# A change to a kernel

A Trainium2 kernel in raw Bass. Each change is traced through the code before it is run; then its result is given, and at the end why.

## The inputs

From the reference program:

~~~python
D_MODEL = 1024
BATCH = 1
SEQ = 512
DEPTH = 2
GRID_W = 64
CTX_LEN = 256
N_EVEN = (DEPTH + 1) // 2
N_ODD = DEPTH // 2
N_MOD = 6
ATT_WIDTH = D_MODEL // 2
HY_WIDTH = D_MODEL - ATT_WIDTH
ATT_V_DIM = 128
ATT_HEADS = ATT_WIDTH // ATT_V_DIM
ATT_QK_DIM = ATT_V_DIM // 2
Q_COLS = ATT_HEADS * 2 * ATT_QK_DIM
K_COLS = ATT_HEADS * 2 * ATT_QK_DIM
V_COLS = ATT_HEADS * ATT_V_DIM
KV_START = Q_COLS
HY_START = Q_COLS + K_COLS + V_COLS
HY_COLS = 3 * HY_WIDTH
IN_COLS = HY_START + HY_COLS
Q_BLOCK = 128
ROPE_BASE = 10000.0
HY_POS_EMB = 33
HY_FILTER_HIDDEN = 64
HY_SHORT_CONV = 3
HY_DECAY_TARGET = 1e-2
HY_FAST_DECAY_PCT = 0.3
HY_SLOW_DECAY_PCT = 1.5
HY_FILTER_STD = 0.005
POOL_WINDOWS = (2, 4, 8, 16)
POOL_GROUPS = len(POOL_WINDOWS)
POOL_GROUP_DIM = D_MODEL // POOL_GROUPS
D_FF = 4 * D_MODEL
NORM_EPS = 1e-6
SUBLN_EPS = 1e-5
LRU_WIDTH = D_MODEL
LRU_BLOCKS = 8
LRU_BLOCK_W = LRU_WIDTH // LRU_BLOCKS
CONV_W = 4
LRU_C = 8.0
MLA_HEADS = 8
QK_NOPE = 128
QK_ROPE = 64
def setup_inputs(seed=0):
    out = dict(first_inputs(seed))
    for name, value in second_inputs(seed + 1).items():
        if name != "x":
            out[name + "_2"] = value
    return out
def setup_inputs(seed=0):
    import zlib
    import numpy as np
    out = dict(_drawn_inputs(seed))
    spreads = {}
    factors = {'norm1_g': 3.292,
     'mix_b_out': 6.543,
     'lam_q1': 7.462,
     'lam_k1': 3.005,
     'lam_q2': 8.0,
     'lam_k2': 6.724,
     'subln_g': 5.003,
     'hy_conv_b': 8.0,
     'hy_pos_b1': 8.0,
     'hy_freq1': 8.0,
     'hy_pos_b2': 7.807,
     'hy_freq2': 8.0,
     'pool_scale': 4.847,
     'conv_b_2': 4.994,
     'lru_ba_2': 47.095,
     'lru_bx_2': 21.934,
     'q_norm_g_2': 8.0,
     'kv_norm_g_2': 8.0,
     'final_norm_g_2': 26.456}
    for name, (base, spread) in spreads.items():
        noise = np.random.default_rng([zlib.crc32(name.encode()), seed]).standard_normal(out[name].shape)
        drawn = base * np.exp(spread * noise) if base else spread * noise
        out[name] = jnp.asarray(drawn.astype(out[name].dtype))
    for name, factor in factors.items():
        out[name] = (out[name] * factor).astype(out[name].dtype)
    return out
~~~

## The kernel

This version passes the check below. Parts that the changes do not touch are left out, as marked.

~~~python
import math
import numpy as np
import concourse.bass as bass
from concourse import mybir
D, T, C = 1024, 512, 256
P = 128
KD = D // P
FF = 4 * D
F2 = -(-8 * D // (3 * 256)) * 256
SLOT = 2048
RING = 3
ADA_COLS = 384
ADA_N = 6 * D // ADA_COLS
ADA_DEEP = 4
CTX_ADA_N = -(-2 * D // ADA_COLS)
# ... lines 16 to 59 left out
        self.cols = {}
def make_stages():
# ... lines 62 to 71 left out
    for (i, s), count in zip(((0, 0), (0, 1), (1, 0), (1, 1), (2, 0), (2, 1)) + tuple((3, s) for s in range(5)),
                             (1, 1, 1, 1, 4, 4, 2, 2, 2, 1, 1)):
# ... lines 74 to 78 left out
    for n, first in enumerate((5, 9, 18)):
# ... lines 80 to 86 left out
        for (st, s), (after, t) in zip(section, section[1:]):
            full = tuple(n for layer, c, n, half in st.ada.get(s, ()) if half)
            if full:
                after.cols[t] = full
        assert not halves and not section[-1][0].ada.get(section[-1][1])
# ... lines 92 to 97 left out
class Signal:
    def __init__(self, nc, ctx, name, step=1):
        self.sem = ctx.enter_context(nc.semaphore(name))
        self.step, self.raised, self.seen = step, 0, {}
    def next(self, me, n=1):
        self.seen[me.name] = self.seen.get(me.name, 0) + n
        return self.seen[me.name] * self.step
class Engine:
# ... lines 106 to 108 left out
    def count(self, ins, sig):
        sig.raised += 1
        self.last = (sig, sig.raised)
        return ins
    def own(self):
        sig, n = self.last
        return sig.sem, n * sig.step
def build(nc, a, out):
# ... lines 117 to 121 left out
    with ctx:
        base0 = (nc.sbuf_base + 31) // 32 * 32
        total = (nc.sbuf_bytes_remaining - 64) // 4
        ctx.enter_context(nc.sbuf_tensor("slab", [P, total], f32))
        cursor = [base0]
        def place(name, shape, dt=f32, at=None):
            size = 4 * int(np.prod(shape[1:]))
            where = cursor[0] if at is None else at
            if at is None:
                cursor[0] += (size + 31) // 32 * 32
# ... lines 132 to 138 stand in the diff
        raw_at = cursor[0]
        raw = place("w_raw", [P, RING, SLOT])
        wl = place("w_lo", [P, RING, SLOT], f32r, at=raw_at)
        wh = place("w_hi", [P, RING, SLOT], f32r)
        small_at = cursor[0]
        small = place("small", [P, 8, T])
        big_at = cursor[0]
        big = place("big", [P, 32, T])
        ada_at = cursor[0]
        ada_w = place("ada_w", [P, 2, 4 * ADA_COLS])
        extra = place("extra", [P, 6, T], at=ada_at)
        staging = place("staging", [P, 2, T])
        rstd = place("rstd", [P, T])
        sq = place("squares", [P, 2, T])
        t1 = place("t1", [P, T])
        ones = place("ones", [P, P])
        ident = place("ident", [P, P])
        causal = place("causal", [P, P])
        acc = place("ada_acc", [P, ADA_COLS])
        vec = place("vec", [P, VEC_N])
        mods = place("mods", [P, 2, 48])
        modc = place("mods_ctx", [P, 3 * CTX_ADA_N])
        sc = place("sig_c", [P, 16])
        sc2 = place("silu_c", [P, 8, 2])
        gain = place("gain", [P, 8])
        gainc = place("gain_ctx", [P, 8])
        decay4 = place("lru_decay", [P, 16])
        cols = place("cols", [P, 32])
        sp = place("softplus", [P, 3, 16])
        shift_acc = place("shift_acc", [P, 2 * P])
        shift_out = place("shift_out", [P, 2])
        warm = place("warm", [P, 1])
        eps12 = place("eps12", [P, 1])
        eps_ones = place("eps_ones", [P, P])
        hid_h = place("hidden_hi", [P, 16, T], f32r, at=big_at)
        hid_l = place("hidden_lo", [P, 16, T], f32r, at=big_at + 4 * 16 * T)
        ch = place("ctx_hi", [P, KD, C], f32r, at=small_at)
        cz = place("ctx_mod", [P, KD, C], at=small_at + 4 * KD * C)
        cl = place("ctx_lo", [P, KD, C], f32r, at=small_at + 4 * KD * C)
        lamp, eps6, eps5, lame, neglam, postg = (cols[:, 0:2], cols[:, 2:3], cols[:, 3:4], cols[:, 4:6],
                                                 cols[:, 6:7], cols[:, 7:8])
        fb = cols[:, 8:10]
        sums, rsum = cols[:, 16:20], cols[:, 20:24]
        negmax = cols[:, 12:16]
        rowmax = cols[:, 24:28]
        ps = ctx.enter_context(nc.psum_tensor("psum", [P, 8, T], f32))
        def B(i, n=T):
            return ps[:, i, 0:n]
# ... lines 187 to 189 left out
        def S(name, step=1):
            if name not in signals:
                signals[name] = Signal(nc, ctx, name, step)
            return signals[name]
        def L(name):
            return S(name, 16)
        w_loaded = [L("w_loaded%d" % r) for r in range(RING)]
# ... lines 197 to 199 left out
        def acc_of(n):
            return sq[:, 0, 0:ADA_COLS] if n < LATE_N and n % 2 else acc[:, :]
        def ada_place(n):
            return (0, CTX_ADA_N + n) if n < LATE_N else ((n - LATE_N) // ADA_N + 1, (n - LATE_N) % ADA_N)
        slot_done = S("slot_done")
        evacuated = S("evacuated")
# ... lines 206 to 211 stand in the diff
        ada_read, ada_stored = S("ada_read"), S("ada_stored")
        mixed, mlp1, mlp2 = stages[0:5], stages[5:9], stages[9:13]
        apart = (0, 1)
        hybrid = [stages[13:22], stages[22:31]]
        sites = [Site(n, *x) for n, x in enumerate((
            (mlp1[0], (0, 24), True), (mlp2[0], (1, 24), False),
# ... lines 218 to 225 left out
        def unscaled(site):
            return (alone_h, alone_l) if site.apart else (xh, xl)
# ... lines 228 to 237 left out
        exp_rows = (big[:, 30, :], big[:, 31, :], sq[:, 0, :])
# ... lines 239 to 251 left out
        def _(eng):
            me = engines["sync"]
            me.e = eng
            def load(dst, src, sig):
                me.count(eng.dma_start(dst, src).then_inc(L(sig).sem, 16), L(sig))
            def load_first_ada(n):
                b = n % ADA_DEEP
                if n >= ADA_DEEP:
                    eng.wait_ge(ada_cols.sem, n - ADA_DEEP + 1)
                for half in range(2):
                    eng.dma_start(first_w[:, b, half, :], a["ada0"][2 * n + half]).then_inc(first_loaded[b].sem, 16)
# ... lines 263 to 266 left out
            def load_slot(st, s):
# ... lines 268 to 270 left out
                eng.dma_start(raw[:, g % RING, 0:st.floats], a["w%d" % st.index][s]).then_inc(w_loaded[g % RING].sem, 16)
                if g >= 2:
                    before, b = slots[g - 2]
                    for layer, c, n, half in before.ada.get(b, []):
                        load_ada(layer, c, n, half)
            def load_stage(st, first=0):
# ... lines 277 to 288 stand in the diff
                load_first_ada(n)
            load_slot(mixed[0], 1)
# ... lines 291 to 297 stand in the diff
                load_stage(st)
            load_slot(mixed[4], 0)
            load_slot(mixed[4], 1)
            eng.wait_ge(S("head1").sem, HEADS1)
            load(big[:, 0:4, :], a["dft_cos"].rearrange("(k p) t -> p k t", p=P), "dft_loaded")
            load(big[:, 4:8, :], a["dft_sin"].rearrange("(k p) t -> p k t", p=P), "dft_loaded")
            load(small[0:33, 6, 0:64], a["pos_w1"], "filter_loaded")
            load(extra[0:33, 0, :], a["pos_z"], "filter_loaded")
            load(small[0:64, 6, 64:128], a["pos_w2"], "filter_loaded")
            load(small[0:64, 4:6, :], a["pos_w3"].rearrange("p (a n) -> p a n", a=2), "filter_loaded")
            load(small[:, 0:4, :], a["decay"].rearrange("(k p) t -> p k t", p=P), "filter_loaded")
            eng.wait_ge(S("taps").sem, 4)
            load(small[:, 4:8, :], a["dft_sin_back"].rearrange("(k p) t -> p k t", p=P), "dft_back_loaded")
# ... lines 311 to 315 left out
            load(small[:, 4, :].bitcast(i32), a["pos2"], "pos2_loaded")
# ... lines 317 to 321 left out
            load(big[:, 8:12, :], a["pool_inv"].rearrange("g p t -> p g t"), "pool_loaded")
            load(big[:, 12:16, :], a["pool_w"].rearrange("p (a n) -> p a n", a=4), "pool_loaded")
            for st in mlp2:
                load_stage(st, 2 if st is mlp2[0] else 0)
            for l in range(2):
# ... lines 327 to 329 left out
                load(small[:, 0:4, :], a["lru_w"][l].rearrange("p (a n) -> p a n", a=4), "lru_loaded")
# ... lines 331 to 334 left out
                for pair in range(HEADS2 // 2):
                    if pair:
                        eng.wait_ge(S("proj_out").sem, 9 * (4 * l + pair))
                    load(w_q, a["w_uq"][l, pair].rearrange("k p n -> p k n"), "proj_loaded")
                    load(w_k, a["w_ukv"][l, pair, :, 0:256], "proj_loaded")
                    load(w_v, a["w_ukv"][l, pair, :, 256:512], "proj_loaded")
# ... lines 341 to 345 left out
            for k in range(KD):
                eng.wait_ge(S("out_ready").sem, k + 1)
                load(out[k * P:(k + 1) * P, :], h[:, k, :], "stored")
            eng.wait_ge(L("stored").sem, 16 * (KD))
        @block.tensor
        def _(eng):
            me = engines["tensor"]
            me.e = eng
            mm = nc.tensor.matmul
# ... lines 355 to 362 left out
            def three(o, w_h, w_l, x_h, x_l, first, last):
                mm(o, w_h, x_h, start=first, stop=False)
                mm(o, w_h, x_l, start=False, stop=False)
                return mm(o, w_l, x_h, start=False, stop=last)
            def slot(st, s, x_h, x_l, wait_k=None, x_read=None):
# ... lines 368 to 372 left out
                if st.name == "v":
                    for o in range(KEYS1 // P):
                        dst = ps[:, 2 * r + (0, 1, 4)[o // 2], (o % 2) * 256:(o % 2) * 256 + 256]
# ... lines 376 to 380 left out
                else:
                    for k in range(st.kt):
                        if wait_k:
                            wait_k(k)
                        for m in range(st.mt):
# ... lines 386 to 388 left out
                            if st.name == "k":
                                ins = three(B(4 + 2 * r + m, C), wh[:, b, w], wl[:, b, w], ch[:, k, :], cl[:, k, :], *ends)
# ... lines 391 to 399 left out
                    ada_column(n)
            def ada_column(n):
                for j in range(3):
                    at = 3 * (n % 2) + j
                    ins = mm(ps[:, 7, at:at + 1], acc_of(n)[:, j * P:(j + 1) * P], ones[:, 0:1],
                             start=True, stop=True)
# ... lines 406 to 418 stand in the diff
                    mm(B(6), ones[:], t1[:], start=True, stop=False)
                    mm(B(6), eps_ones[:], first_sum, start=False, stop=True)
                    ins = mm(B(5), ones[:], first_sum, start=True, stop=True)
                else:
                    ins = mm(B(6), ones[:], t1[:], start=True, stop=True)
                me.count(ins.then_inc(S("ssq_ready").sem, 1), S("ssq_ready"))
            def shift_columns(site):
                eng.wait_ge(S("shift_summed").sem, site.index + 1)
                for o in range(2):
                    ins = mm(ps[:, 4, o:o + 1], shift_acc[:, o * P:(o + 1) * P], ones[:, 0:1], start=True, stop=True)
                ins.then_inc(S("shift_cols").sem, 1)
            def products(st, x_h, x_l, first_waits=True):
                site = site_of.get(st.slot0)
                for s in range(st.slots):
# ... lines 433 to 439 left out
                    else:
                        slot(st, s, x_h, x_l, next_k if s == bool(site) and first_waits else None)
                    ada_columns(st.cols.get(s, ()))
            def mlp(section):
                for n, st in enumerate(section):
                    if st.kt == KD:
# ... lines 446 to 466 stand in the diff
            products(mixed[3], xh, xl, False)
            def scores1(n):
                hd, q = steps1[n]
                for c in range(2):
                    eng.wait_ge(S("exp1").sem, max(0, 2 * (n - 1) + c + 1))
                    r = slice(64 * c, 64 * c + 64)
                    mm(ps[:, 2 * c, :], big[r, hd, q * P:(q + 1) * P], KT1[r, hd, 0:T], start=True, stop=True)
# ... lines 474 to 480 stand in the diff
                for j in range(KEYS1 // P):
                    ins = mm(B(6), big[:, 10 + j, hd * P:(hd + 1) * P], small[:, j, :], start=j == 0, stop=j == 5)
                me.count(ins.then_inc(S("values1").sem, 1), S("values1"))
            def osum1():
                eng.wait_ge(S("osq1").sem, S("osq1").next(me))
                me.count(mm(B(7), ones[:], sq[:, 0, :], start=True, stop=True).then_inc(S("osum1").sem, 1), S("osum1"))
            scores1(0)
            for n, (hd, q) in enumerate(steps1):
# ... lines 489 to 496 left out
                for j in range(KEYS1 // P):
                    ins = nc.tensor.transpose(ps[:, 4 + j // 4, (j % 4) * P:(j % 4 + 1) * P],
                                              rows1(n)[:, j * P:(j + 1) * P], ident[:])
# ... lines 500 to 502 left out
            eng.wait_ge(L("filter_loaded").sem, L("filter_loaded").next(me, 5))
            eng.wait_ge(S("head1").sem, HEADS1)
            me.count(mm(ps[0:64, 0, :], small[0:33, 6, 0:64], extra[0:33, 0, :], start=True, stop=True).then_inc(S("pos_out").sem, 1), S("pos_out"))
            eng.wait_ge(S("sines").sem, S("sines").next(me))
            me.count(mm(ps[0:64, 1, :], small[0:64, 6, 64:128], extra[0:64, 1, :], start=True, stop=True).then_inc(S("pos_out").sem, 1), S("pos_out"))
            eng.wait_ge(S("sines").sem, S("sines").next(me))
            for t in range(4):
                eng.wait_ge(S("taps_used").sem, max(0, t - 1))
                for half in range(2):
                    ins = mm(B(2 + 2 * (t % 2) + half), extra[0:64, 2, t * P:(t + 1) * P], small[0:64, 4 + half, :],
                             start=True, stop=True)
                me.count(ins.then_inc(S("taps").sem, 1), S("taps"))
            for j in range(4):
                eng.wait_ge(S("u_turned").sem, max(0, j - 1))
                for t in range(4):
                    ins = nc.tensor.transpose(ps[:, 6 + j % 2, t * P:(t + 1) * P], big[:, 20 + j, t * P:(t + 1) * P], ident[:])
                me.count(ins.then_inc(S("u_turns").sem, 1), S("u_turns"))
            eng.wait_ge(L("dft_loaded").sem, L("dft_loaded").next(me, 2))
            eng.wait_ge(S("taps_used").sem, 4)
            eng.wait_ge(S("u_turned").sem, 4)
            for t in range(4):
                ins = mm(ps[0:1, 6, :], big[:, 4 + t, 0:1], big[:, 8 + t, :], start=t == 0, stop=t == 3)
            me.count(ins.then_inc(S("nyquist").sem, 1), S("nyquist"))
            for n in range(16):
                which, part, f = n // 8, n // 4 % 2, n % 4
                eng.wait_ge(S("spectrum_out").sem, max(0, n - 3))
                for t in range(4):
                    src = small[:, t, :] if which else big[:, 8 + 4 * part + t, :]
                    ins = mm(B(n % 4), big[:, 4 * part + t, f * P:(f + 1) * P], src, start=t == 0, stop=t == 3)
                me.count(ins.then_inc(S("spectrum").sem, 1), S("spectrum"))
            eng.wait_ge(L("dft_back_loaded").sem, L("dft_back_loaded").next(me))
# ... lines 534 to 543 left out
            eng.wait_ge(L("pool_loaded").sem, L("pool_loaded").next(me, 2))
            for n in range(KD):
# ... lines 546 to 548 left out
                for k in range(2):
                    at = (2 * g + k) * 256 + m * P
# ... lines 551 to 554 left out
            for l in range(2):
                products(hybrid[l][0], xh, xl)
                eng.wait_ge(L("lru_loaded").sem, L("lru_loaded").next(me))
                gates = [(st, s) for st in hybrid[l][1:4] for s in range(st.slots)]
                for n, (st, s) in enumerate(gates):
                    if n < KD:
# ... lines 561 to 565 left out
                        mm(B(bank + 1), LRU_W[:, 8 + t, :], big[:, t, :], start=True, stop=True).then_inc(S("gates_out").sem, 1)
                    if n == KD:
# ... lines 568 to 570 left out
                        mm(B(5), ones[:], latent2, start=True, stop=True).then_inc(S("latents_summed").sem, 1)
# ... lines 572 to 574 left out
                def proj2(pair, o):
                    if o == 0:
                        eng.wait_ge(L("proj_loaded").sem, L("proj_loaded").next(me, 3))
# ... lines 578 to 590 left out
                def scores2(i):
# ... lines 592 to 599 left out
                    mm(dst, qk[hd][:, q * P:keys], qk[3 + hd][:, 0:keys], start=True, stop=False)
                    mm(dst, qk[2][rows, q * P:keys], big[rows, 27, 0:keys], start=False, stop=True).then_inc(S("scores2").sem, 1)
                def values2(hd):
# ... lines 603 to 607 left out
                    for j in range(4):
                        ins = mm(ps[:, 7, j * P:T], v2[:, j, hd % 2 * P:(hd % 2 + 1) * P], extra[:, j, j * P:T],
# ... lines 610 to 616 left out
                for i in range(steps2):
# ... lines 618 to 620 left out
                    if pair + 1 < HEADS2 // 2:
                        for o in ahead.get(i % 8, ()):
# ... lines 623 to 628 left out
                    for j in range(q + 1):
                        ins = nc.tensor.transpose(ps[:, 5 + n % 2, j * P:(j + 1) * P],
                                                  exp_rows[n % 3][:, j * P:(j + 1) * P], ident[:])
                    ins.then_inc(S("turns2").sem, 1)
                values2(HEADS2 - 1)
                products(hybrid[l][4], xh, xl)
                mlp(hybrid[l][5:])
            row_sums()
        @block.scalar
        def _(eng):
            me = engines["scalar"]
# ... lines 640 to 656 stand in the diff
                eng.wait_ge(*me.own())
            def norm_his(outs, tiles):
                for o, x in zip(outs, tiles):
                    eng.wait_ge(S("y_ready").sem, S("y_ready").next(me))
                    me.count(act(o, x, ACT.Copy).then_inc(S("hi_ready").sem, 1), S("hi_ready"))
                    eng.wait_ge(*me.own())
            def ready_root():
                act(warm[:], eps12[:], ACT.Sqrt)
            def tile_part(m, site=None):
                before = sum_added.seen.get("scalar", 0)
                if site is merged:
                    if m:
                        eng.wait_ge(sum_added.sem, before + 2 * m - 2)
                    act(sq[:, 0, :] if m else first_sum, h[:, m, :], ACT.Square)
                    act(sq[:, 1, :] if m else t1[:], h[:, m, :], ACT.Square,
                        scale=V("final_g", m)).then_inc(part_squared.sem, 1)
                else:
                    if m >= 3:
                        eng.wait_ge(sum_added.sem, before + m - 2)
                    act(sq[:, m % 2, :] if m else t1[:], h[:, m, :], ACT.Square).then_inc(part_squared.sem, 1)
# ... lines 677 to 680 left out
            def root(site=None):
                eng.wait_ge(S("root_used").sem, S("root_ready").raised)
                eng.wait_ge(S("ssq_ready").sem, S("ssq_ready").next(me))
# ... lines 684 to 687 left out
            def scaled_his(site):
# ... lines 689 to 691 left out
                for k in range(KD):
# ... lines 693 to 699 left out
                    me.count(act(xh[:, k, :], sq[:, k % 2, :], ACT.Identity, bias=shift[:, k:k + 1]).then_inc(S("hi_ready").sem, 1), S("hi_ready"))
# ... lines 701 to 724 left out
            def lru_in(s, o, r, dst):
                if s == 0:
                    return act(dst, sq[:, o, :], ACT.Identity, bias=shift_out[:, o:o + 1])
                return act(dst, B(2 * r + o), ACT.Copy)
            def angle_sine(st, s):
                if st is mlp1[1] and s in (2, 4):
                    eng.wait_ge(S("angles2").sem, S("angles2").next(me))
                    at = small[:, 5 if s == 2 else 6, :]
                    me.count(act(at, at, ACT.Sin).then_inc(S("sines2").sem, 1), S("sines2"))
            def mlp(section, site=None):
                for st in section:
                    if st is section[-1]:
                        ready_root()
                    for s in range(st.slots):
# ... lines 739 to 744 left out
                        elif st.name == "up":
                            if g not in site_of:
                                eng.wait_ge(slot_done.sem, g + 1)
                            for o in range(2):
                                q = st.staged0 + 2 * s + o
                                eng.wait_ge(staging_used.sem, q - 1)
                                if g in site_of:
                                    ins = act(staging[:, q % 2, :], sq[:, o, :], ACT.Relu, bias=shift_out[:, o:o + 1])
# ... lines 753 to 756 left out
                                act(hid_h[:, 2 * s + o, :], staging[:, q % 2, :], ACT.Square).then_inc(hid_hi_ready.sem, 1)
                        elif st.name == "gateup":
                            if g in site_of:
                                ins = act(staging[:, s % 2, :], sq[:, 0, :], ACT.Silu, bias=shift_out[:, 0:1])
# ... lines 761 to 766 left out
            eng.wait_ge(L("vec_loaded").sem, L("vec_loaded").next(me))
            act(sc[:, 0:8], V("c", 0, 8), ACT.Sigmoid)
            me.count(act(sc[:, 8:16], V("c_ctx", 0, 8), ACT.Sigmoid).then_inc(S("sig_c").sem, 1), S("sig_c"))
            eng.wait_ge(*me.own())
            eng.wait_ge(S("consts_ready").sem, S("consts_ready").next(me))
            eng.wait_ge(S("sp_abs").sem, S("sp_abs").next(me))
# ... lines 773 to 779 stand in the diff
            norm_root([ctx_in[:, k, :] for k in range(KD)], C, D, eps6, {0: "ctx_loaded"})
            split_hi(0)
            norm_his([xh[:, k, :] for k in range(KD)], [xz[:, k, :] for k in range(KD)])
            split_hi(1)
            norm_his([ch[:, k, :] for k in range(KD)], [cz[:, k, :] for k in range(KD)])
            ident_f = ACT.Identity
            stage(mixed[0], lambda s, o, r, dst: act(dst, B(2 * r + o), ident_f, bias=V("mix_b_in", 2 * s + o)))
            stage(mixed[1], lambda s, o, r, dst: act(
                dst[:, 0:T if o < 2 else C], B(2 * r + o) if o < 2 else B(4 + 2 * r + o - 2, C), ident_f,
                bias=V("mix_b_in", 4 + 2 * s + o % 2)))
            stage(mixed[2], lambda s, o, r, dst: act(
                dst[:, 0:256], ps[:, 2 * r + (0, 1, 4)[o // 2], (o % 2) * 256:(o % 2) * 256 + 256], ACT.Copy))
            stage(mixed[3], lambda s, o, r, dst: act(dst, B(2 * r + o), ident_f, bias=V("mix_b_in", 12 + 2 * s + o)))
            def exps1(n):
                for c in range(2):
# ... lines 795 to 801 left out
                    me.count(act(dst, ps[:, 2 * c:2 * c + 2, :].rearrange("p a t -> p (a t)")[:, 0:KEYS1],
                                         ACT.Exp, bias=negmax[:, 2 * (n % 2) + c:2 * (n % 2) + c + 1], scale=64 ** -0.5,
                                         accum_out=sums[:, 2 * (n % 2) + c:2 * (n % 2) + c + 1]).then_inc(S("exp1").sem, 1), S("exp1"))
                    eng.wait_ge(*me.own())
            def osq1(hd):
                eng.wait_ge(S("values1").sem, hd + 1)
                me.count(act(sq[:, 0, :], B(6), ACT.Square).then_inc(S("osq1").sem, 1), S("osq1"))
# ... lines 809 to 815 left out
            for n, (hd, q) in enumerate(steps1):
# ... lines 817 to 821 left out
                me.count(act(small[:, 0:6, q * P:(q + 1) * P],
                                        ps[:, 4:6, :].rearrange("p a t -> p (a t)")[:, 0:KEYS1].rearrange("p (j t) -> p j t", t=P),
# ... lines 824 to 842 left out
            me.count(act(sq[0:1, 0, :], ps[0:1, 6, :], ACT.Copy, scale=V("dft_scale", p=1)).then_inc(S("nyquist_read").sem, 1), S("nyquist_read"))
# ... lines 844 to 871 left out
            for l in range(2):
# ... lines 873 to 889 left out
                def latent_squares():
# ... lines 891 to 893 left out
                    act(latent2, big[:, 26, :], ACT.Square).then_inc(S("latents_squared").sem, 1)
# ... lines 895 to 926 left out
                def exps2(n):
# ... lines 928 to 931 left out
                    act(exp_rows[c][:, 0:keys], B(2 + c, keys), ACT.Exp, bias=negmax[:, c:c + 1], scale=192 ** -0.5,
# ... lines 933 to 937 left out
                for i in range(steps2):
                    n, pair, q = n0 + i, i // 8, i % 4
                    if pair + 1 < HEADS2 // 2:
                        for o in ahead.get(i % 8, ()):
# ... lines 942 to 958 left out
        @block.vector
        def _(eng):
            me = engines["vector"]
            me.e = eng
            v = nc.vector
            def inverse_root(n=T):
# ... lines 965 to 970 stand in the diff
                    me.count(v.tensor_tensor(o, x, rstd[:, 0:n], ALU.mult).then_inc(me.done.sem, 1), me.done)
                eng.wait_ge(*me.own())
                root_free()
            def modulated(tiles, g, shift, x_h, x_l):
                def low(k):
                    eng.wait_ge(S("hi_ready").sem, S("hi_ready").next(me))
                    me.count(v.tensor_tensor(x_l[k], tiles[k], x_h[k].bitcast(f32), ALU.subtract).then_inc(x_ready.sem, 1), x_ready)
                    eng.wait_ge(*me.own())
                for k, x in enumerate(tiles):
# ... lines 980 to 983 left out
                low(len(tiles) - 1)
            def split_norm(tiles, n, g, shift, x_h, x_l):
                inverse_root(n)
                def los(k):
                    eng.wait_ge(S("hi_ready").sem, S("hi_ready").next(me))
                    me.count(v.scalar_tensor_tensor(x_l[k], sq[:, k % 2, 0:n], shift[:, k:k + 1],
                                                          x_h[k].bitcast(f32), ALU.add, ALU.subtract).then_inc(x_ready.sem, 1), x_ready)
                    eng.wait_ge(*me.own())
                for k, x in enumerate(tiles):
                    ins = v.scalar_tensor_tensor(sq[:, k % 2, 0:n], x, g[:, k:k + 1], rstd[:, 0:n], ALU.mult, ALU.mult)
# ... lines 994 to 997 left out
                los(len(tiles) - 1)
            def part_sum(m, site=None):
                eng.wait_ge(part_squared.sem, part_squared.next(me))
                if m and site is merged:
                    me.count(v.tensor_tensor(first_sum, first_sum, sq[:, 0, :], ALU.add).then_inc(sum_added.sem, 1), sum_added)
                    eng.wait_ge(*me.own())
                    me.count(v.tensor_tensor(t1[:], t1[:], sq[:, 1, :], ALU.add).then_inc(sum_added.sem, 1), sum_added)
                    eng.wait_ge(*me.own())
                elif m:
                    me.count(v.tensor_tensor(t1[:], t1[:], sq[:, m % 2, :], ALU.add).then_inc(sum_added.sem, 1), sum_added)
# ... lines 1008 to 1027 left out
            def scale_tiles(site):
# ... lines 1029 to 1031 left out
                me.count(v.tensor_copy(shift_out[:], ps[:, 4, 0:2]).then_inc(me.done.sem, 1), me.done)
# ... lines 1033 to 1035 left out
                for o in range(2):
                    me.count(v.tensor_tensor(sq[:, o, :], B(2 * (site.g0 % 2) + o), rstd[:], ALU.mult).then_inc(scaled.sem, 1), scaled)
                    eng.wait_ge(*me.own())
                root_free()
            def root_free():
                me.count(v.tensor_copy(cols[:, 31:32], cols[:, 30:31]).then_inc(S("root_used").sem, 1), S("root_used"))
# ... lines 1042 to 1047 left out
            def rope(dst, src, cos, sin, free=None):
                me.count(v.stream_shuffle(t1[:], src, [(j + 16) % 32 for j in range(32)]).then_inc(me.done.sem, 1), me.done)
                eng.wait_ge(*me.own())
                me.count(v.tensor_tensor(sq[:, 1, :], src, cos, ALU.mult).then_inc(me.done.sem, 1), me.done)
# ... lines 1052 to 1056 left out
            def reduce_angle(dst, x, turn, scratch, p=P):
                me.count(v.tensor_scalar(scratch, x, 1.0 / (2 * math.pi), float(turn), ALU.mult, ALU.add).then_inc(me.done.sem, 1), me.done)
# ... lines 1059 to 1069 left out
                if turn:
                    me.count(v.tensor_scalar(dst, dst, turn * 2 * math.pi, None, ALU.add).then_inc(me.done.sem, 1), me.done)
# ... lines 1072 to 1091 left out
            def used(ins, q, wait=False):
# ... lines 1093 to 1096 left out
            def ada_products(layer, n, half):
                c = sc2[:, :, 0] if layer < 2 else V("c_2", 0, 8)
                eng.wait_ge(ada_loaded[half].sem, 16 * (n + 1))
                for k in range(4):
                    w = ada_w[:, half, k * ADA_COLS:(k + 1) * ADA_COLS]
                    kk, to = 4 * half + k, acc_of(n)
# ... lines 1103 to 1112 left out
                if half:
                    me.count(v.tensor_copy(cols[:, 11:12], cols[:, 30:31]).then_inc(acc_ready.sem, 1), acc_ready)
            def ada_store(layer, c, n):
                at = 3 * (n % 2)
                me.count(v.tensor_tensor(mods[:, layer % 2, 3 * c:3 * c + 3], ps[:, 7, at:at + 3], V("ada_b%d" % layer, 3 * c, 3),
                                         ALU.add).then_inc(ada_stored.sem, 1), ada_stored)
            def modulation(st, s):
                if s in st.cols:
                    eng.wait_ge(ada_cols.sem, CTX_ADA_N + st.cols[s][-1] + 1)
# ... lines 1122 to 1125 left out
            def rotary2(st, s):
                if st is mlp1[1] and s == 1:
                    eng.wait_ge(L("pos2_loaded").sem, L("pos2_loaded").next(me))
                    me.count(v.tensor_copy(sq[:, 0, :], small[:, 4, :].bitcast(i32)).then_inc(me.done.sem, 1), me.done)
                    eng.wait_ge(*me.own())
                    me.count(v.tensor_scalar(small[:, 7, :], sq[:, 0, :], 0.0, None, ALU.is_equal).then_inc(me.done.sem, 1), me.done)
                    eng.wait_ge(*me.own())
                    me.count(v.tensor_scalar(sq[:, 0, :], sq[:, 0, :], V("inv_freq"), None, ALU.mult).then_inc(me.done.sem, 1), me.done)
                    eng.wait_ge(*me.own())
                    me.count(reduce_angle(small[:, 5, :], sq[:, 0, :], 0.25, t1[:]).then_inc(S("angles2").sem, 1), S("angles2"))
                    eng.wait_ge(*me.own())
                if st is mlp1[1] and s == 3:
                    me.count(reduce_angle(small[:, 6, :], sq[:, 0, :], 0, t1[:]).then_inc(S("angles2").sem, 1), S("angles2"))
# ... lines 1139 to 1143 left out
            def mlp(section, gate, next_gain, site=None):
                buf, col = gate
                for st in section:
                    if st is section[-1]:
                        next_gain()
                    for s in range(st.slots):
                        g, r = st.slot0 + s, (st.slot0 + s) % 2
                        split_ahead(st, s)
                        if st.name == "up":
                            for o in range(2):
                                q, k = st.staged0 + 2 * s + o, 2 * s + o
                                eng.wait_ge(evacuated.sem, st.evac0 + 2 * s + o + 1)
                                used(v.tensor_tensor(t1[:], staging[:, q % 2, :], staging[:, q % 2, :], ALU.mult), q, wait=True)
# ... lines 1157 to 1215 left out
            x_hi, x_lo = [xh[:, k, :] for k in range(KD)], [xl[:, k, :] for k in range(KD)]
            me.count(v.memset(ones[:], 1.0).then_inc(me.done.sem, 1), me.done)
# ... lines 1218 to 1220 left out
            me.count(v.memset(cols[:, 30:31], 0.0).then_inc(me.done.sem, 1), me.done)
# ... lines 1222 to 1228 left out
            eng.wait_ge(L("vec_loaded").sem, L("vec_loaded").next(me))
            me.count(v.tensor_tensor(lamp[0:64, :], V("lam", 0, 4, 64).rearrange("p (a b) -> p a b", b=2)[:, :, 0],
# ... lines 1231 to 1238 left out
            me.count(v.tensor_tensor(sc2[:, :, 0], sc[:, 0:8], V("c", 0, 8), ALU.mult).then_inc(me.done.sem, 1), me.done)
            eng.wait_ge(*me.own())
            me.count(v.tensor_tensor(sc2[:, :, 1], sc[:, 8:16], V("c_ctx", 0, 8), ALU.mult).then_inc(S("silu_ready").sem, 1), S("silu_ready"))
# ... lines 1242 to 1265 left out
            eng.wait_ge(S("lam_exp").sem, S("lam_exp").next(me))
            me.count(v.tensor_tensor(neglam, lame[:, 1:2], lame[:, 0:1], ALU.subtract).then_inc(me.done.sem, 1), me.done)
            eng.wait_ge(*me.own())
            me.count(v.tensor_scalar(neglam, neglam, -LAM_INIT, None, ALU.add).then_inc(me.done.sem, 1), me.done)
            eng.wait_ge(*me.own())
            me.count(v.tensor_scalar(postg, V("subln_g"), 1.0 - LAM_INIT, None, ALU.mult).then_inc(me.done.sem, 1), me.done)
            eng.wait_ge(*me.own())
            me.count(v.tensor_tensor(fb[0:64, 0:1], V("pos_b1", p=64), V("freq1", p=64), ALU.mult).then_inc(me.done.sem, 1), me.done)
            eng.wait_ge(*me.own())
            me.count(v.tensor_tensor(fb[0:64, 1:2], V("pos_b2", p=64), V("freq2", p=64), ALU.mult).then_inc(me.done.sem, 1), me.done)
# ... lines 1276 to 1285 stand in the diff
            gains(gain[:, :], mods[:, 0, 8:16], V("norm1_g0", 0, 8))
            modulated(x_mod, gain, mods[:, 0, 0:8], x_hi, x_lo)
            split_lo(1)
            me.count(v.tensor_tensor(modc[:], turned[:, :, 1], V("ada_b0", 0, 3 * CTX_ADA_N), ALU.add).then_inc(me.done.sem, 1), me.done)
            eng.wait_ge(*me.own())
            gains(gainc[:, :], modc[:, 8:16], V("norm1_g0", 0, 8))
            modulated(ctx_mod, gainc, modc[:, 0:8], [ch[:, k, :] for k in range(KD)], [cl[:, k, :] for k in range(KD)])
            eng.wait_ge(L("rope1_loaded").sem, L("rope1_loaded").next(me))
            eng.wait_ge(L("vbias_loaded").sem, L("vbias_loaded").next(me))
            for s in range(2):
                for o in range(2):
                    staged(mixed[0], s, o, lambda x, q: used(rope(big[:, 2 * s + o, :], x, big[:, 28, :], big[:, 29, :]), q))
                modulation(mixed[0], s)
            for s in range(2):
                for o in range(4):
                    hd = 2 * s + o % 2
                    if o < 2:
                        staged(mixed[1], s, o, lambda x, q: used(rope(KT1[:, hd, 0:T], x, big[:, 28, :], big[:, 29, :]), q))
                    else:
                        staged(mixed[1], s, o, lambda x, q: used(v.tensor_copy(KT1[:, hd, T:KEYS1], x[:, 0:C]), q))
                modulation(mixed[1], s)
            for s in range(2):
                for o in range(6):
                    c = slice(s * 256, s * 256 + 256)
                    staged(mixed[2], s, o, lambda x, q: used(
                        v.tensor_tensor(big[:, 10 + o, c], x[:, 0:256], big[:, 30, c], ALU.add), q))
                modulation(mixed[2], s)
            for s in range(6):
                for o in range(2):
                    j = 2 * s + o
                    dst = big[:, 16 + j, :] if j < 8 else t1[:]
                    def conv(x, q):
# ... lines 1318 to 1321 left out
                        used(v.scalar_tensor_tensor(dst[:, 0:T - 1], x[:, 1:T], V("conv_w2", j), dst[:, 0:T - 1],
# ... lines 1323 to 1328 left out
            me.count(v.tensor_copy(cols[:, 29:30], cols[:, 30:31]).then_inc(S("proj1_ready").sem, 1), S("proj1_ready"))
            eng.wait_ge(*me.own())
            def max1(n):
                for c in range(2):
                    at = 2 * (n % 2) + c
                    eng.wait_ge(S("scores1").sem, S("scores1").next(me))
                    me.count(v.reduce_max(rowmax[:, at:at + 1], ps[:, 2 * c:2 * c + 2, :].rearrange("p a t -> p (a t)")[:, 0:KEYS1], AX).then_inc(me.done.sem, 1), me.done)
                    eng.wait_ge(*me.own())
                    me.count(v.tensor_scalar(negmax[:, at:at + 1], rowmax[:, at:at + 1], -(64 ** -0.5), None, ALU.mult).then_inc(S("negmax1").sem, 1), S("negmax1"))
                    eng.wait_ge(*me.own())
            def combine1(n):
                at = 2 * (n % 2)
                eng.wait_ge(S("exp1").sem, S("exp1").next(me, 2))
                me.count(v.reciprocal(rsum[:, at:at + 2], sums[:, at:at + 2]).then_inc(me.done.sem, 1), me.done)
                eng.wait_ge(*me.own())
                me.count(v.tensor_tensor(rsum[:, at + 1:at + 2], rsum[:, at + 1:at + 2], neglam, ALU.mult).then_inc(me.done.sem, 1), me.done)
                eng.wait_ge(*me.own())
                me.count(v.tensor_scalar(rows1(n), rows1(n), rsum[:, at:at + 1], None, ALU.mult).then_inc(me.done.sem, 1), me.done)
# ... lines 1347 to 1350 left out
            def head1(hd):
# ... lines 1352 to 1356 left out
                me.count(v.tensor_copy(xh[:, hd, :], t1[:]).then_inc(S("head1").sem, 1), S("head1"))
                eng.wait_ge(*me.own())
                me.count(v.tensor_tensor(xl[:, hd, :], t1[:], xh[:, hd, :].bitcast(f32), ALU.subtract).then_inc(x_ready.sem, 1), x_ready)
# ... lines 1360 to 1375 left out
            eng.wait_ge(L("filter_loaded").sem, L("filter_loaded").next(me, 5))
            for t in range(4):
# ... lines 1378 to 1381 left out
                me.count(v.tensor_tensor(sq[:, 1, :], B(bank + 1), small[:, t, :], ALU.mult).then_inc(me.done.sem, 1), me.done)
                eng.wait_ge(*me.own())
                if t == 0:
                    me.count(v.memset(sq[0:1, 1, :], 0.0).then_inc(me.done.sem, 1), me.done)
                    eng.wait_ge(*me.own())
                me.count(v.tensor_tensor(big[:, 8 + t, :], t1[:], sq[:, 1, :], ALU.add).then_inc(me.done.sem, 1), me.done)
                eng.wait_ge(*me.own())
                me.count(v.tensor_tensor(big[:, 12 + t, :], t1[:], sq[:, 1, :], ALU.subtract).then_inc(S("taps_used").sem, 1), S("taps_used"))
# ... lines 1390 to 1392 left out
            me.count(v.tensor_copy(big[0:1, 28, :], sq[0:1, 0, :]).then_inc(me.done.sem, 1), me.done)
            eng.wait_ge(*me.own())
            for f in range(4):
# ... lines 1396 to 1398 left out
                me.count(v.tensor_tensor(sq[:, 1, :], us, kr, ALU.mult).then_inc(me.done.sem, 1), me.done)
# ... lines 1400 to 1402 left out
                me.count(v.tensor_tensor(us, us, sq[:, 1, :], ALU.add).then_inc(me.done.sem, 1), me.done)
# ... lines 1404 to 1434 left out
            eng.wait_ge(L("pool_loaded").sem, L("pool_loaded").next(me, 2))
# ... lines 1436 to 1477 left out
            for l in range(2):
                eng.wait_ge(ada_stored.sem, LATE_N + (2 + l) * ADA_N)
                scale_tiles(sites[2 + 2 * l])
                for s in range(4):
                    for o in range(2):
                        j = 2 * s + o
                        dst = big[:, j, :]
                        def conv4(x, q):
# ... lines 1486 to 1492 left out
                            used(v.scalar_tensor_tensor(dst[:, 3:T], x[:, 0:T - 3], w(0), dst[:, 3:T], ALU.mult, ALU.add), q, wait=True)
                            me.count(v.tensor_copy(cols[:, 28:29], cols[:, 30:31]).then_inc(S("conv_ready").sem, 1), S("conv_ready"))
# ... lines 1495 to 1544 left out
                eng.wait_ge(L("causal_loaded").sem, 16 * (1))
# ... lines 1546 to 1662 left out
        both = np.stack([gate.reshape(D, F2 // P, P), up.reshape(D, F2 // P, P)], 2).reshape(D, 2 * F2)
# ... lines 1664 to 1699 left out
        .reshape(2, P, 384) for q in range(4)]) for n in range(2)]))
# ... lines 1701 to 1716 left out
~~~

## The check

Each version is built for the chip and then run in the instruction-level simulator with its race detector on. The run must end, and the outputs must be finite and agree with the reference within bounds. A version can fail by a data race, a semaphore race, a deadlock, NaN or inf, wrong values, a read of memory that it has not written, or a refusal by the build. The simulator fills memory that was never written with NaN and refuses most reads of bytes that still belong to an earlier tile. The race detector takes semaphore waits and drains, with what follows from them, as order. Queue order serves between TensorE's matmuls and transposes, except in the row-tile case below; on another engine it does not order a compute instruction's write after an earlier compute instruction's read, whatever the distance. It also counts as data races, when nothing orders them, two engines on one PSUM bank and 32-partition quadrant, reads included; two matmuls from different row tiles of one tiling mode into one bank and quadrant; and two Pool instructions in which different Q7 cores both read or both write the same 16 partitions, the cores being counted from each operand's start partition. A wait on an engine's compute instruction covers its earlier compute instructions. Most reads of SBUF or PSUM bytes last written under another tensor's name are refused, padding included.

## Change 1, to the kernel above

~~~diff
--- before.py
+++ after.py
@@ -132,7 +132,10 @@
                 assert cursor[0] <= base0 + 4 * total, (name, cursor[0])
             return nc.alloc_sbuf_tensor_at(name, list(shape), dt, offset=where)
         h = place("residual", [P, KD, T])
-        xh = place("x_hi", [P, KD, T], f32r)
+        first_at = cursor[0]
+        first_home = place("first_rows", [P, CTX_ADA_N, ADA_COLS])
+        xh = place("x_hi", [P, KD, T], f32r, at=first_at)
+        cursor[0] = first_at + 4 * KD * T
         xz_at = cursor[0]
         xz = place("x_mod", [P, KD, T])
         xl = place("x_lo", [P, KD, T], f32r, at=xz_at)
@@ -206,6 +209,7 @@
         staging_used = S("staging_used")
         x_ready = S("x_ready")
         ada_loaded = [L("ada_loaded0"), L("ada_loaded1")]
+        first_rows = first_home[0:2, :, :]
         first_loaded = [L("first_loaded%d" % b) for b in range(ADA_DEEP)]
         first_w = big[:, 4:28, :].rearrange("p a t -> p (a t)").rearrange("p (b h n) -> p b h n", b=ADA_DEEP, h=2)
         ada_used, acc_ready, ada_cols = S("ada_used"), S("acc_ready"), S("ada_cols")
@@ -277,12 +281,14 @@
                 for s in range(first, st.slots):
                     load_slot(st, s)
             load(vec[:], a["vec"], "vec_loaded")
+            load(ident[:], a["ident"], "ident_loaded")
+            load_first_ada(0)
             for half in range(2):
                 k4 = slice(4 * half, 4 * half + 4)
                 load(h[:, k4, :], a["xT"].rearrange("(k p) t -> p k t", p=P)[:, k4, :], "x_loaded%d" % half)
             load(big[:, 0:4, :].rearrange("p a (b t) -> p (a b) t", t=C),
                  a["ctxT"].rearrange("(k p) t -> p k t", p=P), "ctx_loaded")
-            for n in range(ADA_DEEP):
+            for n in range(1, ADA_DEEP):
                 load_first_ada(n)
             load_slot(mixed[0], 0)
             for n in range(ADA_DEEP, CTX_ADA_N):
@@ -291,7 +297,6 @@
             load(big[:, 28:30, :], a["rope1"].rearrange("b p t -> p b t"), "rope1_loaded")
             load(big[:, 30, :], a["v_bias"], "vbias_loaded")
             load_slot(mixed[1], 0)
-            load(ident[:], a["ident"], "ident_loaded")
             load(causal[:], a["causal"], "causal_loaded")
             load_stage(mixed[1], 1)
             for st in mixed[2:4]:
@@ -406,13 +411,17 @@
                 ins.then_inc(ada_cols.sem, 1)
             def first_ada(n):
                 eng.wait_ge(first_loaded[n % ADA_DEEP].sem, 32 * (n // ADA_DEEP + 1))
-                for j in range(3):
-                    at = 8 + 6 * n + 2 * j
-                    for kk in range(KD):
-                        w = kk % 4 * ADA_COLS + j * P
-                        ins = mm(ps[:, 7, at:at + 2], first_w[:, n % ADA_DEEP, kk // 4, w:w + P], sc2[:, kk, :],
-                                 start=kk == 0, stop=kk == KD - 1)
+                for kk in range(KD):
+                    at = kk % 4 * ADA_COLS
+                    ins = mm(ps[0:2, n, 0:ADA_COLS], sc2[:, kk, :], first_w[:, n % ADA_DEEP, kk // 4, at:at + ADA_COLS],
+                             start=kk == 0, stop=kk == KD - 1)
                 ins.then_inc(ada_cols.sem, 1)
+            def turn(n):
+                eng.wait_ge(ada_used.sem, n + 1)
+                for t in range(3):
+                    ins = mm(ps[:, 7, 8 + 6 * n + 2 * t:10 + 6 * n + 2 * t], first_rows[0:2, n, t * P:(t + 1) * P],
+                             ident[0:2, 0:2], start=True, stop=True)
+                return ins
             def row_sums(site=None):
                 eng.wait_ge(sum_added.sem, sum_added.next(me, 2 * (KD - 1) if site is merged else KD - 1))
                 if site is merged:
@@ -446,21 +455,24 @@
                         products(st, xh, xl, first_waits=n == 0)
                     else:
                         products(st, hid_h, hid_l)
-            def square_sums(tiles, n=T):
-                for k in range(tiles):
-                    eng.wait_ge(S("sq_ready").sem, S("sq_ready").next(me))
-                    ins = mm(B(6, n), ones[:], sq[:, k % 2, 0:n], start=k == 0, stop=k == tiles - 1)
-                    if k < tiles - 1:
-                        me.count(ins.then_inc(S("sq_used").sem, 1), S("sq_used"))
-                me.count(ins.then_inc(S("ssq_ready").sem, 1), S("ssq_ready"))
+            def first_sum_of(n):
+                eng.wait_ge(S("sq_summed").sem, S("sq_summed").next(me))
+                me.count(mm(B(6, n), ones[:], t1[:, 0:n], start=True, stop=True).then_inc(S("ssq_ready").sem, 1), S("ssq_ready"))
             eng.wait_ge(S("consts_ready").sem, S("consts_ready").next(me))
-            me.count(mm(ps[:, 0, 0:2], ones[0:64, :], lamp[0:64, :], start=True, stop=True).then_inc(S("lam_sums").sem, 1), S("lam_sums"))
-            square_sums(KD)
+            me.count(mm(ps[:, 6, 0:2], ones[0:64, :], lamp[0:64, :], start=True, stop=True).then_inc(S("lam_sums").sem, 1), S("lam_sums"))
             eng.wait_ge(S("silu_ready").sem, S("silu_ready").next(me))
+            eng.wait_ge(L("ident_loaded").sem, L("ident_loaded").next(me))
             first_ada(0)
-            square_sums(KD, C)
-            for n in range(1, CTX_ADA_N):
+            first_ada(1)
+            first_sum_of(T)
+            turn(0)
+            first_ada(2)
+            turn(1)
+            first_sum_of(C)
+            for n in range(3, CTX_ADA_N):
                 first_ada(n)
+                turn(n - 1)
+            me.count(turn(CTX_ADA_N - 1).then_inc(S("ada_turned").sem, 1), S("ada_turned"))
             products(mixed[0], xh, xl)
             products(mixed[1], xh, xl)
             products(mixed[2], xh, xl, False)
@@ -474,7 +486,6 @@
                     me.count(mm(ps[:, 2 * c + 1, 0:C], big[r, hd, q * P:(q + 1) * P],
                                            KT1[r, hd, T:KEYS1], start=True, stop=True).then_inc(S("scores1").sem, 1), S("scores1"))
             eng.wait_ge(S("proj1_ready").sem, S("proj1_ready").next(me))
-            eng.wait_ge(L("ident_loaded").sem, L("ident_loaded").next(me))
             def values1(hd):
                 eng.wait_ge(S("turned1").sem, 4 * hd + 4)
                 eng.wait_ge(S("head1").sem, hd)
@@ -640,17 +651,15 @@
             me.e = eng
             act = nc.scalar.activation
             def norm_root(tiles, n, width, eps, loaded):
-                used = S("sq_used").seen.get("scalar", 0)
-                before = S("ssq_ready").seen.get("scalar", 0)
-                eng.wait_ge(S("ssq_ready").sem, before)
+                added = S("sq_added").seen.get("scalar", 0)
+                eng.wait_ge(S("ssq_ready").sem, S("ssq_ready").seen.get("scalar", 0))
                 for k, x in enumerate(tiles):
                     if k in loaded:
                         eng.wait_ge(L(loaded[k]).sem, 16)
-                    if k >= 2:
-                        eng.wait_ge(S("sq_used").sem, max(0, used + k - 1))
-                    me.count(act(sq[:, k % 2, 0:n], x, ACT.Square).then_inc(S("sq_ready").sem, 1), S("sq_ready"))
-                    eng.wait_ge(*me.own())
-                S("sq_used").seen["scalar"] = used + len(tiles) - 1
+                    if k >= 3:
+                        eng.wait_ge(S("sq_added").sem, added + k - 2)
+                    act(sq[:, k % 2, 0:n] if k else t1[:, 0:n], x, ACT.Square).then_inc(S("sq_ready").sem, 1)
+                S("sq_added").seen["scalar"] = added + len(tiles) - 1
                 eng.wait_ge(S("ssq_ready").sem, S("ssq_ready").next(me))
                 eng.wait_ge(S("root_used").sem, S("root_ready").raised)
                 me.count(act(rstd[:, 0:n], B(6, n), ACT.Sqrt, bias=eps, scale=1.0 / width).then_inc(S("root_ready").sem, 1), S("root_ready"))
@@ -773,7 +782,7 @@
             me.count(act(sp[:, 0, :], sp[:, 1, :], ACT.Exp, scale=-1.0).then_inc(S("sp_exp").sem, 1), S("sp_exp"))
             eng.wait_ge(*me.own())
             eng.wait_ge(S("lam_sums").sem, S("lam_sums").next(me))
-            me.count(act(lame, ps[:, 0, 0:2], ACT.Exp).then_inc(S("lam_exp").sem, 1), S("lam_exp"))
+            me.count(act(lame, ps[:, 6, 0:2], ACT.Exp).then_inc(S("lam_exp").sem, 1), S("lam_exp"))
             eng.wait_ge(*me.own())
             ctx_in = big[:, 0:4, :].rearrange("p a (b t) -> p (a b) t", t=C)
             norm_root([h[:, k, :] for k in range(KD)], T, D, eps6, {0: "x_loaded0", 4: "x_loaded1"})
@@ -965,6 +974,17 @@
                 eng.wait_ge(S("root_ready").sem, S("root_ready").next(me))
                 me.count(v.reciprocal(rstd[:, 0:n], rstd[:, 0:n]).then_inc(me.done.sem, 1), me.done)
                 eng.wait_ge(*me.own())
+            def summed(tiles, n):
+                for k in range(tiles):
+                    eng.wait_ge(S("sq_ready").sem, S("sq_ready").next(me))
+                    if k:
+                        sig = S("sq_added")
+                        me.count(v.tensor_tensor(t1[:, 0:n], t1[:, 0:n], sq[:, k % 2, 0:n], ALU.add).then_inc(sig.sem, 1), sig)
+                        eng.wait_ge(*me.own())
+                me.count(v.tensor_copy(cols[:, 10:11], cols[:, 30:31]).then_inc(S("sq_summed").sem, 1), S("sq_summed"))
+            def row_copy(n):
+                eng.wait_ge(ada_cols.sem, n + 1)
+                v.tensor_copy(first_rows[:, n, :], ps[0:2, n, 0:ADA_COLS]).then_inc(ada_used.sem, 1)
             def normed(tiles, n, outs):
                 inverse_root(n)
                 for x, o in zip(tiles, outs):
@@ -1276,10 +1296,18 @@
             eng.wait_ge(*me.own())
             ctx_in = big[:, 0:4, :].rearrange("p a (b t) -> p (a b) t", t=C)
             x_mod, ctx_mod = [xz[:, k, :] for k in range(KD)], [cz[:, k, :] for k in range(KD)]
+            summed(KD, T)
+            row_copy(0)
+            summed(KD, C)
+            row_copy(1)
             normed(h_tiles, T, x_mod)
+            row_copy(2)
             normed([ctx_in[:, k, :] for k in range(KD)], C, ctx_mod)
+            row_copy(3)
             split_lo(0)
-            eng.wait_ge(ada_cols.sem, CTX_ADA_N)
+            row_copy(4)
+            row_copy(5)
+            eng.wait_ge(S("ada_turned").sem, S("ada_turned").next(me))
             turned = ps[:, 7, 8:8 + 6 * CTX_ADA_N].rearrange("p (m b) -> p m b", b=2)
             me.count(v.tensor_tensor(mods[:, 0, 0:3 * CTX_ADA_N], turned[:, :, 0], V("ada_b0", 0, 3 * CTX_ADA_N), ALU.add).then_inc(me.done.sem, 1), me.done)
             eng.wait_ge(*me.own())
~~~

### Trace

1. Hunks in order.
- SBUF: `first_home` [P, 6, 384] goes at `first_at`, `xh` lies over it, and the cursor ends at `first_at + 4 * KD * T`.
- `first_rows` is partitions 0:2 of that tensor.
- Sync: `ident` and `load_first_ada(0)` move to the front, and the later loop starts at 1.
- Tensor: `first_ada` gives a [2, 384] row in bank n. `turn(n)` puts three [128, 2] columns into bank 7 and waits on `ada_used`.
- Tensor: `square_sums` becomes `first_sum_of` on `t1`. `lam_sums` moves to bank 6, the interleaving is new, and `ada_turned` is new.
- The later `ident_loaded` wait goes.
- Scalar: `norm_root` uses `t1`, `sq` and `sq_added`; `lame` is read from bank 6.
- Vector: `summed`, `row_copy` (increments `ada_used`), and the new call order, ending with a wait on `ada_turned`.

2. Space and aliasing. CTX_ADA_N = ceil(2048/384) = 6, so `first_home` takes 6*384*4 = 9216 bytes inside the 16384 of `xh`. The layout after it does not move. Is `xh` written while `turn` still reads `first_rows`? `norm_his` waits on `y_ready` for each tile. The tiles that it splits come through `modulated`, which the vector engine reaches after `eng.wait_ge(S("ada_turned").sem, ...)`. That increment sits on the last turn, and matmuls complete in program order. Each `xh` tile is written under its own name before products read it. This closes, save that the `y_ready` increment itself is in left-out lines.

3. Loads. `first_w` is 24*512 = 12288 floats = 4*2*1536. Tiles 0 to 3 use buffers 0 to 3. For n = 4 sync waits `ada_cols >= 1`, and for n = 5 it waits 2. `first_ada(4)` waits 32*2 = 64 on buffer 0. `ident` is waited for before the first turn. The counts hold.

4. Operands. `first_ada`: stationary `sc2[:, kk, :]` is K=128, M=2; moving is 384 columns; the output of 384 fp32 fits one bank. kk = 0 starts, kk = 3 is at 3*384 = 1152, kk = 4 returns to 0 in half 1, kk = 7 stops. `turn`: K=2, M=128, N=2 with the 2x2 identity gives out[m, b] = row[b, m], the layout `turned` expects. For n = 5, t = 2 the columns are 42:44, and the read covers 8:44. Each turn has start=True and accumulates nothing, so clearing bank 7's bits is harmless. All turns use row tile 0.

5. PSUM overlap. Does the vector engine read bank n while the PE writes it? `row_copy(n)` waits `ada_cols >= n + 1`, the last write there before products. Products reach banks 0 to 5 only after turn(5), which waits `ada_used >= 6`. At this point only `row_copy` has raised it, provided no `ada_products` has run; those come later on the vector queue. Bank 6: `lame` is read and waited on through own() before the first square. The T sum follows `sq_summed` 1. The C sum follows `sq_summed` 2, which needs squares issued after the T root; the root's own() wait stands before them.

6. Squares. k=0 goes to `t1`, k=1 to `sq[1]`, k=2 to `sq[0]`. k=3 waits added+1, the add of k=1; k=7 waits added+5, the add of k=5. Seven adds per pass, so the second pass starts from 7. Its `t1` write follows the `ssq_ready` wait, so the PE has finished reading. `cols[:, 10:11]` lies outside the named slices, and its second write follows own() waits. Closed.

7. Deadlock? Vector: summed T, copy 0, summed C, copy 1, normed T, copy 2, normed C, copy 3, split_lo(0), copies 4 and 5. PE: ada 0, ada 1, sum T, turn 0, ada 2, turn 1, sum C, ada 3, turn 2, ada 4, turn 3, ada 5, turn 4, turn 5. Turn 1 needs copy 1, which needs the C squares, which need sum T: already issued. Copy 3 needs the C root, which needs sum C and `root_used` 1 from normed T. Copy 5 needs ada 5, issued before turn 4. No cycle.

8. `ada_used` was not created by this change: the declaration `ada_used, acc_ready, ada_cols = ...` is context. Who else uses it? No printed line of the old kernel increments or waits on it; the body of `load_ada` and the end of the loop in `ada_products` are left out. What must exist there? `ada_w` has two halves. Sync refills a half with `load_ada`, and `ada_products` reads it after `ada_loaded[half] >= 16 * (n + 1)`. A release from vector to sync is needed before each refill. `acc_ready` comes once per two halves, from a separate tiny copy, and `ada_cols` belongs to the PE. The declared signal whose name and place fit the release is `ada_used`, one per half.

9. Under that use, take half-load m = 2n + half. It needs product m - 2, that is a count of m - 1. The six `row_copy` increments all land before the first `ada_products`, and the diff changes neither `load_ada` nor its threshold. A wait for m - 1 then passes with only m - 7 products done. For m = 2 to 7 it passes on the row copies alone.

10. Does the weight ring order it otherwise? `load_slot(g)` loads the halves of slot g - 2. `raw` shares its bytes with `wl`, so its reuse must follow the matmuls of slot g - 3. The vector engine runs `modulation` of slot g - 3 only after staging that slot's outputs, later than those matmuls. The DMA into a half may therefore go out while `ada_products` of the earlier slot reads it. `ada_loaded` orders data before use, not use before refill. Nothing printed closes this.

11. Weighing. Rows, turns, squares, banks and the `xh` alias all close on printed waits. The remaining fault is the shared count: six extra increments on an existing semaphore with no shifted threshold. That rests on an inference about left-out lines; if the old signal had no other user, the version would pass. The more probable forecast is a race between a modulation weight DMA into `ada_w` and the vector reads of it.

Verdict before the run: it fails with a data race (chance of passing: 40 in 100).

### Result

The version passed the check. It also gave the right result on a Trainium2 chip.

## Why change 1 passed

A near version failed with a data race:

~~~text
PsumBankConflict: PSUM bank conflict (core 0): PE WRITE(psum) and the earlier Activation READ(psum) both use PSUM bank 0, partitions 0-31, and nothing orders them: the earlier instruction is Activation instruction #4 and engine PE is only synchronized with Activation instructions through #2.
Prior Instruction I-12106 : ACT Activation wait:S[lam_sums]>=1 out=[dt.float32@cols_77_set+4:[[32, 128], [1, 2]]] in=[dt.float32@psum_set:[[4096, 128], [1, 2]], 0, 1, 0] func=ActivationFunctionType.Exp  update:S[lam_exp]++1
[cut]
~~~

From that version to this one:

~~~diff
--- before.py
+++ after.py
@@ -460,5 +460,5 @@
                 me.count(mm(B(6, n), ones[:], t1[:, 0:n], start=True, stop=True).then_inc(S("ssq_ready").sem, 1), S("ssq_ready"))
             eng.wait_ge(S("consts_ready").sem, S("consts_ready").next(me))
-            me.count(mm(ps[:, 0, 0:2], ones[0:64, :], lamp[0:64, :], start=True, stop=True).then_inc(S("lam_sums").sem, 1), S("lam_sums"))
+            me.count(mm(ps[:, 6, 0:2], ones[0:64, :], lamp[0:64, :], start=True, stop=True).then_inc(S("lam_sums").sem, 1), S("lam_sums"))
             eng.wait_ge(S("silu_ready").sem, S("silu_ready").next(me))
             eng.wait_ge(L("ident_loaded").sem, L("ident_loaded").next(me))
@@ -783,5 +783,5 @@
             eng.wait_ge(*me.own())
             eng.wait_ge(S("lam_sums").sem, S("lam_sums").next(me))
-            me.count(act(lame, ps[:, 0, 0:2], ACT.Exp).then_inc(S("lam_exp").sem, 1), S("lam_exp"))
+            me.count(act(lame, ps[:, 6, 0:2], ACT.Exp).then_inc(S("lam_exp").sem, 1), S("lam_exp"))
             eng.wait_ge(*me.own())
             ctx_in = big[:, 0:4, :].rearrange("p a (b t) -> p (a b) t", t=C)
~~~

The easiest break was PSUM bank 0. `first_ada(0)` now writes `ps[0:2, n, 0:ADA_COLS]` with n = 0. Before it, TensorE waits for `consts_ready`, `silu_ready`, `ident_loaded` and `first_loaded`; none of these follows the Exp into `lame`. The near version still had the Exp read `ps[:, 0, 0:2]`. Its message names that read, Activation instruction #4, against a PE write in bank 0, with PE synchronized only through #2. The write's own line is cut, but the first TensorE write to bank 0 after the sum is the first matmul of `first_ada(0)`.

Here the sum goes to `ps[:, 6, 0:2]`. The next TensorE write to bank 6 is `first_sum_of(T)`. It waits for `sq_summed`, which vector raises after all eight `sq_ready`. ScalarE issues its first square only after the `eng.wait_ge(*me.own())` behind the Exp, so the read is finished.

The kernel before the change also read bank 0. After the sum, its matmuls before `products` used banks 6 and 7, and `square_sums` likewise waited on squares issued after the Exp.

The deciding rule, in the message and the PSUM page of the Trainium skill, is that two engines on one bank and quadrant need an order, whatever the columns.

The trace in hindsight. Steps 8 to 10 went wrong. From the context line `ada_used, acc_ready, ada_cols = S("ada_used"), ...`, step 8 inferred a vector-to-sync release "whose name and place fit". Step 9 gave it thresholds, m - 1 against m - 7 products, that no printed line contains, and step 10 built a DMA race on them. Step 11 then called that shared count "the remaining fault" and the race the more probable outcome, and the verdict followed from it.

The printed users are only `row_copy`, which increments, and `turn`, which waits n + 1; those counts agree. That supports a pass, and the run shows no race. It does not show how the `ada_w` refill is ordered.

Step 5 did close bank 6 through the own() wait. It never said why the move was needed: bank 0 is now written by `first_ada(0)` under waits that do not cover the Exp. That was the real risk. It was readable by listing TensorE's waits before its first bank 0 write.

To carry over. When early matmuls move to other PSUM banks, list for each newly written bank the last access, read or write, by each other engine, and check that a wait before the first write covers it, even when the columns or the data are unrelated.
